# A change to a kernel

A Trainium2 kernel in Tile. Each change is traced through the code before it is run; then its result is given, and at the end why.

## The inputs

From the reference program:

~~~python
D_MODEL = 1024
BATCH = 1
SEQ = 1024
DEPTH = 1
DEC_BATCH = 1
DEC_SEQ = 1024
PAST_LEN = 128
GRID_W = 64
GLA_HEADS = 4
GLA_DK = 64
GLA_DV = 128
GLA_KEY = GLA_HEADS * GLA_DK
GLA_VAL = GLA_HEADS * GLA_DV
GLA_RANK = 16
GLA_TAU = 16.0
GLA_CHUNK = 64
POOL_GROUPS = 4
POOL_GC = 64
POOL_WIDTH = POOL_GROUPS * POOL_GC
POOL_WINDOWS = (2, 4, 8, 16)
NA_HEADS = 4
NA_HD = 64
NA_WIDTH = NA_HEADS * NA_HD
NA_WIN_R = 8
NA_WIN_C = 16
N_BRANCH = 3
D_FF = -(-8 * D_MODEL // (3 * 256)) * 256
DEEPNORM_ALPHA = (2 * DEPTH) ** 0.25
DEEPNORM_BETA = (8 * DEPTH) ** -0.25
LN_EPS = 1e-5
RMS_EPS = 1e-6
IN_SIZES = (GLA_KEY, GLA_KEY, GLA_VAL, GLA_VAL, 2 * GLA_RANK, POOL_WIDTH, 3 * NA_WIDTH, N_BRANCH * D_MODEL)
D_IN = sum(IN_SIZES)
IN_OFFSETS = [int(v) for v in np.cumsum(IN_SIZES)[:-1]]
kernel_name = 'hybrid_gla_pool_natten_encoder'
_first_inputs = setup_inputs
_narrow_inputs = setup_inputs
~~~

The reference program's inputs, by name, type and shape:

~~~text
x_prompt: float32 [1, 1024, 1024]
x_sample: float32 [1, 1024, 1024]
w_in: float32 [1, 1024, 5664]
gla_up_f: float32 [1, 16, 256]
gla_up_b: float32 [1, 16, 256]
gla_bias_f: float32 [1, 256]
gla_bias_b: float32 [1, 256]
gla_norm: float32 [1, 128]
pool_w: float32 [1, 4, 64, 64]
pool_scale: float32 [1, 256]
na_rpb: float32 [1, 4, 15, 31]
w_br_a: float32 [1, 512, 1024]
w_br_b: float32 [1, 256, 1024]
w_br_c: float32 [1, 256, 1024]
w_out: float32 [1, 1024, 1024]
ln1_g: float32 [1, 1024]
ln1_b: float32 [1, 1024]
w_gate: float32 [1, 1024, 2816]
w_up: float32 [1, 1024, 2816]
w_down: float32 [1, 2816, 1024]
ln2_g: float32 [1, 1024]
ln2_b: float32 [1, 1024]
~~~

## The kernel

This version passes the check below. Parts that the changes do not touch are left out, as marked.

~~~python
from collections import deque
import numpy as np
import concourse.bass as bass
import concourse.tile as tile
from concourse import mybir
F32 = mybir.dt.float32
F32R = mybir.dt.float32r
U32 = mybir.dt.uint32
AF = mybir.ActivationFunctionType
ALU = mybir.AluOpType
PSUM = bass.MemoryType.PSUM
DRAM = bass.MemoryType.DRAM
T = 1024
D = 1024
NK = 8
# ... lines 16 to 22 left out
MM512 = 0.227
# ... lines 24 to 30 left out
        self.hi, self.lo = hi, lo
class Side:
    def __init__(self):
        self.q = deque()
        self.after = deque()
        self.credit = 0.0
        self.rate = 0.0
    def flush(self):
        while self.after:
            self.after.popleft()[1]()
    def attach(self, steps, over_us):
        self.q.extend(steps)
        self.rate = len(self.q) / max(over_us, 1e-6)
        self.credit = 0.0
    def tick(self, us):
        self.flush()
        self.credit += us * self.rate
        while self.credit >= 1.0 and self.q:
            self.credit -= 1.0
            self.flush()
            self.q.popleft()()
    def drain(self):
        self.flush()
# ... lines 54 to 59 stand in the diff
        self.const, self.pgp, self.small, self.ps, self.dram = pools
        self.side = Side()
        self.order = []
        self.raws = []
        self.n_dma = 0
        self.n_prep = 0
        self.n_split = 0
        self.n_done = 0
        self.chunks = []
        self.pre = []
        self.outs = []
        self.nraw = NRAW
        self.kept = {}
    def page(self, name, dt=F32):
        return self.pgp.tile([128, 512], dt, tag="pg", name=name)
# ... lines 75 to 83 left out
    def split_psum(self, ps, hi, lo):
        self.nc.scalar.copy(hi, ps)
        self.nc.vector.tensor_tensor(out=lo, in0=ps, in1=hi, op=ALU.subtract)
    def unit(self, src, shape):
        _, a, b = shape
        per = max(1, 512 // b)
        raws = []
        for a0 in range(0, a, per):
            n = min(per, a - a0)
            for b0 in range(0, b, 512):
                w = min(512, b - b0)
                if isinstance(src, list):
# ... lines 96 to 101 left out
    def quartet_units(self, key, src):
# ... lines 103 to 105 left out
        if key in self.kept:
            d = self.kept[key]
            whole = {1: blocks[1, 1], 2: blocks[2, 1], 3: blocks[2, 2]}
            for j, i in enumerate(self.SUMS):
                whole[i] = d[:, j, :].rearrange("p (a b) -> p a b", a=n)
            return {i: dict(raws=[raw(whole[i])], one=True) for i in whole}
        d = self.keep(key)
# ... lines 113 to 116 left out
    def keep(self, key):
        self.kept[key] = self.dram.tile([128, 4, 512], F32, tag="t" + "_".join(map(str, key)), name="t" + "_".join(map(str, key)), bufs=1)
        return self.kept[key]
    def sum_steps(self, items):
        nc = self.nc
        steps, nop = [], lambda: None
        for j, (key, src) in enumerate(items):
            d, B = self.keep(key), {}
# ... lines 125 to 130 left out
            def sums(out, x, y, B=B, e=e):
                e.tensor_tensor(out=B[out], in0=B[x], in1=B[y], op=ALU.subtract)
            def store(B=B, d=d):
                for j, x in enumerate(((1, 1), (2, 2), (1, 2), (2, 1))):
                    nc.sync.dma_start(out=d[:, j, :], in_=B.pop(x))
            steps += [load, nop, nop, lambda f=sums: f((1, 1), (1, 2), (1, 1)), lambda f=sums: f((1, 2), (2, 2), (1, 2)),
                      lambda f=sums: f((2, 2), (2, 2), (1, 1)), lambda f=sums: f((2, 1), (2, 1), (2, 2)), nop, store]
# ... lines 138 to 140 left out
        for src, c0, n in r["src"]:
            self.nc.sync.dma_start(out=raw[:, :, c0:c0 + n], in_=src)
        r["raw"] = raw
    def split(self, src, shape=None, of=None):
        hi, lo = self.page("wh", F32R), self.page("wl", F32R)
        if shape is not None:
            n = shape * src.shape[2]
            hi, lo = (x[:, 0:n].rearrange("p (a b) -> p a b", a=shape) for x in (hi, lo))
        self.nc.scalar.copy(hi, src)
        self.side.after.append((of, lambda: self.nc.vector.tensor_tensor(out=lo, in0=src, in1=hi, op=ALU.subtract)))
        return hi, lo
    def prepare(self, u):
# ... lines 153 to 157 left out
        def comb(name, x, y):
            p = self.page("wt").rearrange("p (a b) -> p a b", a=a)
            self.nc.gpsimd.tensor_tensor(out=p, in0=x, in1=y, op=ALU.subtract)
# ... lines 161 to 195 left out
    def chunk(self, us, fn, units=(), ahead=AHEAD):
        self.chunks.append(dict(us=us, fn=fn, units=list(units), ahead=ahead))
    def hook(self, fn):
        self.chunk(0.0, fn)
    def run(self):
        order = []
        t = 0.0
        seen = set()
        for c in self.chunks:
            c["t"] = t
            for u in c["units"]:
                if id(u) not in seen:
                    seen.add(id(u))
                    u["t"] = t - u.get("lead", 0.0)
                    order.append(u)
            t += c["us"]
        order.sort(key=lambda u: u["t"])
        self.order = order
        known = {}
        for u in order:
# ... lines 216 to 222 left out
        for c in self.chunks:
            if c["us"]:
                self.side.flush()
                self.advance(c["t"] + c["us"] + c["ahead"])
                if any(u is x for u, _ in self.side.after for x in c["units"]):
                    self.side.flush()
            c["fn"]()
    def advance(self, upto):
        order = self.order
        while self.n_split < len(order) and order[self.n_split]["t"] <= upto:
            u = order[self.n_split]
# ... lines 234 to 238 left out
            while self.n_done < self.n_dma and not self.raws[self.n_done]["users"]:
                self.n_done += 1
        n = self.n_split
        while n < len(order) and order[n]["t"] <= upto + PREP:
# ... lines 243 to 245 left out
    def advance_prep(self, n):
        while self.n_prep < n:
            u = self.order[self.n_prep]
# ... lines 249 to 256 left out
    def fetch(self, n):
        while self.n_dma < n:
# ... lines 259 to 262 left out
    def const_gla(self):
# ... lines 264 to 269 left out
        for i, n in enumerate("fb"):
# ... lines 271 to 281 left out
        def fin():
            nc.scalar.copy(self.up, raw3)
            for p in (32, 96):
                sl = slice(p, p + 32)
                nc.vector.tensor_tensor(out=self.up[sl], in0=raw3[sl], in1=self.up[sl], op=ALU.subtract)
# ... lines 287 to 300 left out
    def const_misc(self):
# ... lines 302 to 305 left out
        for i, ws in enumerate(((2, 4), (8, 16))):
            for g, wd in enumerate(ws):
# ... lines 308 to 346 left out
            def f():
                b = self.bank("s")
                g = self.G[pr][hf][:, j0:j0 + 7, :]
                nc.tensor.matmul(b[:, 0:280], mt[:, 128:256], g.rearrange("p j c -> p (j c)"), start=True, stop=True)
                nc.vector.tensor_copy(g, b[:, 0:280].rearrange("p (j c) -> p j c", j=7))
                bc = lambda x: x.rearrange("p (o c) -> p o c", o=1).to_broadcast([128, 7, 40])
                nc.vector.copy_predicated(g, bc(outm[:, 40 * hf:40 * hf + 40]), bc(mt[:, 0:40]))
            return f
        return [mask] + [fin(0, hf, j0) for hf in range(2) for j0 in (0, 7)], [fin(1, hf, j0) for hf in range(2) for j0 in (0, 7)]
    def xload(self, s, half, st, hs=(0, 1)):
        for h in hs:
            for t in range(4 * half, 4 * half + 4):
                p = self.page("xs")
                self.nc.sync.dma_start(out=p, in_=self.xs[s][0, t * 128:(t + 1) * 128, h * 512:(h + 1) * 512])
                st[t, h] = p
    def xt_steps(self, S, half, st):
        def step(k):
            def f():
                b = self.bank("s")
                for i in range(4):
                    src = st[4 * half + i, k // 4][:, (k % 4) * 128:(k % 4) * 128 + 128]
                    self.nc.tensor.transpose(b[:, i * 128:(i + 1) * 128], src, self.ident)
                hi, lo = self.page("xTh", F32R), self.page("xTl", F32R)
                self.split_psum(b, hi, lo)
                S.xT[k][half] = Pair(hi, lo)
                return b
            return f
        steps = [step(k) for k in range(NK)]
        if half == 0:
            def whole(k):
                def f():
                    p = S.xT[k][0]
                    S.xf[k] = self.page("xf")
                    self.nc.gpsimd.tensor_tensor(out=S.xf[k], in0=p.hi, in1=p.lo, op=ALU.add)
                return f
            return steps, [whole(k) for k in (0, 4, 1, 5, 2, 6, 3, 7)]
        def two(k):
            def f():
# ... lines 385 to 423 stand in the diff
        return p.hi[:, c:c + 128], p.lo[:, c:c + 128]
    def w_cols(self, name, c0, n, k0=0, nk=NK):
        return self.ins[name][0, k0 * 128:(k0 + nk) * 128, c0:c0 + n].rearrange("(k p) c -> p k c", p=128)
    def fm_product(self, b, u, xT, th, last=True):
        for k in range(NK):
            p = xT[k][th]
            self.mm3(b, self.w(u, k, 0, 128), (p.hi, p.lo), k == 0, k == NK - 1)
            if k == 3 or (last and k == 7):
                self.side.tick(12 * MM512)
    def fm_unit(self, S, c0, evac):
        u = self.unit(self.w_cols("w_in", c0, 128), [128, NK, 128])
        for th in range(2):
            def f(th=th):
                b = self.bank("m")
                self.fm_product(b, u, S.xT, th, False)
                evac(b, th)
                self.side.tick(12 * MM512)
            self.chunk(24 * MM512, f, [u])
    def tm_block(self, S, c0, evac):
        us = [self.unit(self.w_cols("w_in", c0, 256, 4 * i, 4), [128, 4, 256]) for i in range(2)]
        def part(tp):
            def f():
                b = self.bank("m")
                for t in (2 * tp, 2 * tp + 1):
                    o = b[:, (t % 2) * 256:(t % 2) * 256 + 256]
                    for k in range(NK):
                        self.mm3(o, self.xt(S, k, t), self.w(us[k // 4], k % 4, 0, 256), k == 0, k == NK - 1)
                    if t % 2 == 0:
                        self.side.tick(12 * MM512)
                evac(b, tp)
                self.side.tick(12 * MM512)
            return f
        for tp in range(4):
            self.chunk(24 * MM512, part(tp), us)
    def cv_lr(self, S, first):
        nc = self.nc
        S.lrT = [None, None]
        S.cv = self.dram.tile([T, 256], F32, tag="cv", name="cv")
        banks = {}
        ks = ((0, 3), (3, 3), (6, 2))
# ... lines 464 to 471 stand in the diff
                u = self.unit([(src[:, O_CV:O_CV + 256].rearrange("(k p) c -> p k c", p=128), 0, 256),
                               (src[:, O_LR:O_LR + 32].rearrange("(k p) c -> p k c", p=128), 256, 32)], [128, n, 288])
                for j in range(2):
                    def f(i=i, j=j, k0=k0, n=n, u=u, hf=hf):
                        for t in (4 * hf + 2 * j, 4 * hf + 2 * j + 1):
                            if i == 0:
                                banks[t] = self.bank("m")
                            for kk in range(n):
                                k = k0 + kk
                                self.mm3(banks[t][:, 0:288], self.xt(S, k, t), self.w(u, kk, 0, 288), k == 0, k == NK - 1)
                            if i == 2:
                                self.cv_evac(S, banks.pop(t), t)
                        self.side.tick(2 * n * 3 * 0.123)
                    self.chunk(2 * n * 3 * 0.123, f, [u], 2.5)
    def cv_evac(self, S, b, t):
# ... lines 487 to 492 left out
        src = b[:, 256:288].rearrange("p (d r) -> p d r", d=2)
        nc.vector.tensor_copy(lr[:, :, 0:16], src)
        nc.vector.tensor_copy(lr[:, :, 32:48], src)
        nc.vector.tensor_tensor(out=lr[:, :, 16:32], in0=src, in1=lr[:, :, 0:16], op=ALU.subtract)
        if t % 2 == 0:
            S.cvs = self.page("cvs")
        nc.scalar.copy(S.cvs[:, (t % 2) * 256:(t % 2) * 256 + 256], b[:, 0:256])
# ... lines 500 to 502 left out
        if t % 4 == 3:
            lrp = S.lrp
            def step():
                b2 = self.bank("s")
                for i in range(4):
                    sl = slice(i * 128, i * 128 + 128)
                    nc.tensor.transpose(b2[:, sl], lrp[:, sl].bitcast(F32), self.ident)
                if h == 0:
                    S.lrT[0] = self.page("lrT", F32R)
                    S.lrT[1] = self.page("lrT", F32R)
                    nc.vector.memset(S.lrT[0][64:128, 0:1].bitcast(F32), 0.0)
                nc.scalar.copy(S.lrT[h][0:64, :], b2[0:64, :])
                nc.vector.tensor_copy(S.lrT[h][64:128, 1:512], b2[64:128, 0:511])
                if h == 0:
                    nc.vector.tensor_copy(S.lrT[1][64:128, 0:1], b2[64:128, 511:512])
            S.lr_steps.append(step)
    def z_steps(self, S, h):
        nc = self.nc
        st = {}
# ... lines 522 to 538 left out
        def z4(th):
            def f():
                a, t = st["a"][th], st["t"][th]
                v = self.page("zv")
                st.setdefault("v", []).append(v)
                v4 = v.rearrange("p (j l) -> p j l", j=4)
                nc.gpsimd.memset(v4[:, :, 63:64], 0.0)
                for j in range(4):
                    o = j * 128
                    nc.vector.tensor_tensor_scan(out=v[:, o + 64:o + 128], data0=a[:, o + 64:o + 128],
                                                 data1=t[:, o + 64:o + 128], initial=0.0, op0=ALU.add, op1=ALU.subtract)
                    r = slice(o + 63, o if o else 0, -1)
                    nc.vector.tensor_tensor_scan(out=self.rev(v, o, o + 63), data0=self.rev(t, o + 1, o + 64),
                                                 data1=self.rev(a, o + 1, o + 64), initial=0.0, op0=ALU.add, op1=ALU.subtract)
            return f
        def z5():
            c = self.tiny([128, 8], "zc")
            e = self.tiny([128, 8], "ze")
            for th in range(2):
                a, t, v = (x[th].rearrange("p (j l) -> p j l", j=4) for x in (st["a"], st["t"], st["v"]))
                cs = c[:, 4 * th:4 * th + 4].rearrange("p (j l) -> p j l", l=1)
                nc.vector.tensor_tensor(out=cs, in0=a[:, :, 0:1], in1=t[:, :, 0:1], op=ALU.subtract)
                nc.vector.tensor_tensor(out=cs, in0=cs, in1=v[:, :, 0:1], op=ALU.subtract)
# ... lines 562 to 575 left out
            st.clear()
        return [z1, z2, z3, z4(0), z4(1), z5]
    def rev(self, t, a, b):
        base = t[:, a:b]
        ap = [list(x) for x in base.ap]
# ... lines 581 to 602 left out
    def v_evac(self, S, pr):
        def f(b, tp):
            p = self.page("v")
            self.nc.scalar.copy(p, b)
            S.v[pr].append(p)
# ... lines 608 to 610 left out
        def f(b, tp):
            t = self.page("ogt")
            nc.scalar.activation(t, b, AF.Tanh, scale=0.5)
            nc.vector.scalar_tensor_tensor(out=t, in0=t, scalar=1.0, in1=b, op0=ALU.add, op1=ALU.mult)
            t4 = t.rearrange("p (i c) -> p i c", c=128)
            g = self.gn.rearrange("p (o c) -> p o c", o=1).to_broadcast([128, 4, 128])
            nc.gpsimd.tensor_tensor(out=t4, in0=t4, in1=g, op=ALU.mult)
            S.og[pr].append(t)
        return f
    def gla_steps(self, S, h):
        nc = self.nc
        pr, hi_ = h // 2, h % 2
        st = {}
# ... lines 624 to 626 left out
        def g1(b_):
            def f():
                b = self.bank("s")
                for j in range(4 * b_, 4 * b_ + 4):
                    nc.tensor.transpose(b[:, (j % 4) * 128:(j % 4) * 128 + 128], blk(S.k[h], j), self.ident)
                p = self.page("kt")
                nc.scalar.copy(p, b)
                st.setdefault("kt", []).append(p)
# ... lines 635 to 668 left out
            def f():
                bf = self.bank("s")
                bb = self.bank("s")
                for j in range(4 * b_, 4 * b_ + 4):
                    sl = slice((j % 4) * 128, (j % 4) * 128 + 128)
                    nc.tensor.matmul(bb[:, sl], blk(S.k[h], j)[64:128], blk(S.q[h], j)[64:128], start=True, stop=True)
                    nc.tensor.matmul(bf[:, sl], blk(S.k[h], j)[0:64], blk(S.q[h], j)[0:64], start=True, stop=True)
                a = self.page("at")
                v3 = lambda x: x.rearrange("p (j l) -> p j l", j=4)
                bc = lambda x: x.rearrange("p (o l) -> p o l", o=1).to_broadcast([128, 4, 128])
                nc.vector.tensor_tensor(out=v3(a), in0=v3(bb), in1=bc(self.w2), op=ALU.mult)
                nc.vector.copy_predicated(v3(a), bc(self.lt), v3(bf))
                st[("a", b_)] = a
            return f
        def g5(b_):
            def f():
                b = self.bank("s")
                a = st.pop(("a", b_))
                for j in range(4 * b_, 4 * b_ + 4):
                    sl = slice((j % 4) * 128, (j % 4) * 128 + 128)
                    nc.tensor.matmul(b[:, sl], a[:, sl], vv(j), start=True, stop=False)
                    nc.tensor.matmul(b[:, sl], blk(S.q[h], j), blk(st["s"], j), start=False, stop=True)
                ss = self.tiny([128, 4], "ss")
                y = self.page("y")
                for i in range(4):
                    sl = slice(i * 128, i * 128 + 128)
                    nc.scalar.activation(y[:, sl], b[:, sl], AF.Square, accum_out=ss[:, i:i + 1])
                nc.gpsimd.tensor_scalar(out=ss, in0=ss, scalar1=1.0 / 128, scalar2=RMS_EPS, op0=ALU.mult, op1=ALU.add)
                nc.gpsimd.tensor_tensor(out=ss, in0=ss, in1=self.mhalf[:, 0:4], op=ALU.pow)
                st[("o", b_)] = (b, ss, y)
            return f
        def g6(b_):
            def f():
                b, ss, y = st.pop(("o", b_))
                for i in range(4):
                    sl = slice(i * 128, i * 128 + 128)
                    nc.vector.scalar_tensor_tensor(out=y[:, sl], in0=b[:, sl], scalar=ss[:, i:i + 1], in1=og(4 * b_ + i),
                                                   op0=ALU.mult, op1=ALU.mult)
                S.ya_tok[h].append(y)
                if b_ == 1:
                    st.clear()
                    S.q[h] = S.k[h] = None
                    if hi_ == 1:
                        S.v[pr] = S.og[pr] = None
            return f
        return [g1(0), g1(1), g2(0), g2(1), g4(0), g3, g4(1), g5(0), g5(1), g6(0), g6(1)]
    def gla_y_steps(self, S):
        nc = self.nc
        S.ya = [[None, None] for _ in range(4)]
# ... lines 718 to 720 left out
                def f(h=h, th=th):
                    b = self.bank("s")
                    y = S.ya_tok[h][th]
                    for i in range(4):
                        sl = slice(i * 128, i * 128 + 128)
                        nc.tensor.transpose(b[:, sl], y[:, sl], self.ident)
                    S.ya_tok[h][th] = None
                    hi, lo = self.page("yah", F32R), self.page("yal", F32R)
                    self.split_psum(b, hi, lo)
                    S.ya[h][th] = Pair(hi, lo)
                steps.append(f)
        return steps
    def pin_evac(self, S, i):
        nc = self.nc
        def f(b, th):
            if th == 0:
                S.pseg[i] = [self.page("pseg") for _ in range(4)]
                nc.gpsimd.memset(S.pseg[i][0][:, 0:8], 0.0)
                nc.gpsimd.memset(S.pseg[i][3][:, 264:272], 0.0)
            t0 = 512 * th
            for g in range(4):
                lo, hi = max(256 * g - 8, t0), min(256 * g + 264, t0 + 512)
                if lo < hi:
                    c = lo - (256 * g - 8)
                    nc.scalar.copy(S.pseg[i][g][:, c:c + hi - lo], b[:, lo - t0:hi - t0])
        return f
    def pool_steps(self, S):
        nc = self.nc
        steps = []
        S.yb = [[None, None] for _ in range(2)]
        L = 272
        dm = {}
        for i in range(2):
            for g in range(4):
                def f(i=i, g=g):
# ... lines 756 to 773 left out
                    for s, t in src:
                        nc.vector.scalar_tensor_tensor(out=d[s, o:o + 256], in0=t[s, 8:264], scalar=self.rw[s, i:i + 1],
                                                       in1=p[s, 8:264], op0=ALU.mult, op1=ALU.subtract)
                        for edge, c, r in ((0, 8, 0), (3, 256, 8)):
                            if g == edge:
                                e = d[s, o + c - 8:o + c]
                                nc.vector.tensor_tensor(out=e, in0=t[s, c:c + 8], in1=self.rc[s, i, r:r + 8], op=ALU.mult)
                                nc.vector.tensor_tensor(out=e, in0=e, in1=p[s, c:c + 8], op=ALU.subtract)
                steps.append(f)
            for th in range(2):
                def f2(i=i, th=th):
# ... lines 785 to 789 left out
                    nc.vector.scalar_tensor_tensor(out=lo, in0=b, scalar=sc, in1=hi, op0=ALU.mult, op1=ALU.subtract)
# ... lines 791 to 794 left out
        def f(b, th):
            p = self.page("cq")
            self.nc.scalar.activation(p, b, AF.Copy, scale=-0.125)
            S.cq[pr].append(p)
        return f
    def ck_evac(self, S, pr):
        def f(b, th):
            hi, lo = self.page("ckh", F32R), self.page("ckl", F32R)
            self.split_psum(b, hi, lo)
            S.ck[pr].append(Pair(hi, lo))
# ... lines 805 to 807 left out
        S.cvh = []
# ... lines 809 to 813 left out
    def na_steps(self, S, pr):
        nc = self.nc
        st = {}
        S.yc[pr] = [None, None]
# ... lines 818 to 820 left out
        def load():
            slot, pages = 0, []
            st["v"] = {}
            for hf in range(2):
                for starts in ((0, 3, 6, 9), (12,), (2, 5, 8, 11), (4, 7, 10), (14,)):
                    n, keys = len(starts), 120 if starts[0] < 14 else 80
                    done = 0
                    while done < n:
# ... lines 829 to 840 left out
        def prep(g):
# ... lines 842 to 845 left out
            for i in range(2):
# ... lines 847 to 852 left out
                nc.gpsimd.tensor_tensor(out=lo, in0=x, in1=hi, op=ALU.subtract)
# ... lines 854 to 879 left out
        def transp(g):
            s = st.pop(("p", g))
            last = 120 if rows[g // 2] == 9 else 80
            b = self.bank("s")
            for i, n in enumerate((120, 120, last)):
                nc.tensor.transpose(b[0:n, i * 128:i * 128 + 128], s[:, i * 120:i * 120 + n], self.ident)
            p = self.page("pt")
            if last == 120:
                nc.scalar.copy(p[0:120, 0:384], b[0:120, 0:384])
            else:
                nc.scalar.copy(p[0:120, 0:256], b[0:120, 0:256])
                nc.scalar.copy(p[0:80, 256:384], b[0:80, 256:384])
            st["pt", g] = p
        def pv(g):
# ... lines 894 to 898 left out
            last = 120 if rows[rp] == 9 else 80
            for i, n in enumerate((120, 120, last)):
# ... lines 901 to 912 left out
            if g == 15:
                st.clear()
                S.cq[pr] = S.ck[pr] = None
        def step(g):
            def f():
                if g < 16:
                    score(g)
                    if g + 2 < 16:
                        prep(g + 2)
                if 0 <= g - 2 < 16:
                    transp(g - 2)
                if 0 <= g - 3 < 16:
                    pv(g - 3)
            return f
        return load, [lambda: (prep(0), prep(1))] + [step(g) for g in range(19)]
    def gates(self, S, brs):
# ... lines 929 to 936 left out
        def out(Q, c, src, b):
            p = self.page("gt") if b else src
            nc.scalar.activation(p, src, AF.Tanh, scale=0.5)
            self.side.after.append((None, lambda: nc.sync.dma_start(out=Q["d"][:, c % 10 - 1, c // 10 - 1, :], in_=p)))
# ... lines 941 to 944 left out
        def product(Q, i):
            def f():
                b, start = self.strassen_banks(Q, i)
                wh, wl = Q["ops"][i]["op"]
                for k in range(4):
                    self.mm3(b, (wh[:, k, :], wl[:, k, :]), S.gop[i][k], start and k == 0, k == 3, skip_group_check=True)
                    if k == 1:
                        self.side.tick(6 * MM512)
                Q["ops"][i].pop("op")
                if i == 1:
                    Q["s1"] = self.copy_out(b, "s1")
                elif i == 2:
                    add(Q, 11, "s1", Q.pop("Z"))
# ... lines 958 to 967 left out
                self.side.tick(6 * MM512)
            return f
        order = [(q, i) for i in (1, 2, 6, 5, 7, 4, 3) for q in (0, 1)]
        order += [x for x in self.product_order(len(qs)) if x not in order]
        for n, i in order:
            self.chunk(12 * MM512, product(qs[n], i), [qs[n]["ops"][i]], 5.0)
# ... lines 974 to 980 left out
        S.gt[br, f_, th] = t
# ... lines 982 to 1003 left out
            def f():
                g = self.bank("m")
                self.fm_product(g, ug, S.xT, th, False)
                m = self.page("gt")
                nc.scalar.activation(m, g, AF.Tanh, scale=0.5)
                self.side.tick(12 * MM512)
                gated(m, uc[f_], S.yc, th)
                S.m[f_][th] = m
                if (f_, th) == (NK - 1, 1):
                    S.yc = None
                    S.xT = [[None, None] for _ in range(NK)]
            self.chunk(30 * MM512, f, [ug, uc[f_][0]])
        def b(n, f_, th):
            def f():
                if n + 1 < len(tiles):
                    self.gate_load(S, 1, *tiles[n + 1])
                t, m = S.gt.pop((1, f_, th)), S.m[f_][th]
                gated(t, ub[f_], S.yb, th)
                nc.vector.tensor_tensor(out=m, in0=m, in1=t, op=ALU.add)
                if n == len(tiles) - 1:
                    S.yb = None
# ... lines 1025 to 1042 left out
            def f(n=n, f_=f_, th=th):
                if n + ahead < len(tiles):
                    self.gate_load(S, 0, *tiles[n + ahead])
                y = self.branch_product(ua[f_], S.ya, th)
                self.side.tick(12 * MM512)
                t, m = S.gt.pop((0, f_, th)), S.m[f_][th]
                nc.vector.scalar_tensor_tensor(out=t, in0=t, scalar=1.0, in1=y, op0=ALU.add, op1=ALU.mult)
                nc.vector.tensor_tensor(out=m, in0=m, in1=t, op=ALU.add)
                hi, lo = self.page("mh", F32R), self.page("ml", F32R)
                nc.scalar.activation(hi, m, AF.Copy, scale=0.5)
                self.side.after.append((None, lambda: nc.vector.scalar_tensor_tensor(
                    out=lo, in0=m, scalar=0.5, in1=hi, op0=ALU.mult, op1=ALU.subtract)))
                S.m[f_][th] = Pair(hi, lo)
                if n == len(tiles) - 1:
                    S.ya = None
                    self.side.flush()
            self.chunk(12 * MM512, f, [ua[f_][0]], 3.0)
    def spill(self, name, ys):
        nc, steps, back = self.nc, [], []
        for k in range(len(ys)):
            for th in range(2):
                d = self.dram.tile([128, 2, 512], F32, tag=f"{name}{k}{th}", name=f"{name}{k}{th}")
                def store(k=k, th=th, d=d):
                    y = ys[k][th]
                    for j, x in enumerate((y.hi, y.lo)):
# ... lines 1068 to 1071 left out
        def load():
            for k, th, d in back:
                y = ys[k][th] = Pair(self.page(name + "h", F32R), self.page(name + "l", F32R))
                for j, x in enumerate((y.hi, y.lo)):
                    nc.sync.dma_start(out=x.bitcast(F32), in_=d[:, j, :])
        return steps, load
    def wout(self, S, s):
        nc = self.nc
        S.acc = [[None, None] for _ in range(8)]
        S.x1f = {}
        S.xop = {i: [None] * 4 for i in range(1, 8)}
        S.x1e = self.dram.tile([T, D], F32, tag="x1e", name="x1e")
        self.hook(lambda: setattr(self, "nraw", NRAW))
        self.hook(lambda: self.ln_bcast([S], "ln1"))
        self.hook(lambda: self.side.attach(S.sums[1], 62.0))
# ... lines 1087 to 1092 left out
        for ch in range(2):
            us = []
            for i in range(4):
                src = self.ins["w_out"][0, i * 256:(i + 1) * 256, ch * 512:(ch + 1) * 512].rearrange("(k p) c -> p k c", p=128)
                us.append(self.unit(src, [128, 2, 512]))
                us[-1]["lead"] = (0.5 if ch else 0.1) * (3 - i) * 24 * MM512
            for t in range(8):
                def f(ch=ch, t=t, us=us):
# ... lines 1101 to 1105 left out
                    nc.sync.dma_start(out=a, in_=self.xs[s][0, t * 128:(t + 1) * 128, ch * 512:(ch + 1) * 512])
                    S.acc[t].append(a)
                    sl = slice(tt * 128, tt * 128 + 128)
                    for k in range(NK):
                        mp = S.m[k][th]
                        self.mm3(b, (mp.hi[:, sl], mp.lo[:, sl]), self.w(us[k // 2], k % 2, 0, 512), k == 0, k == NK - 1)
                        if k % 2 == 1:
                            self.side.tick(6 * MM512)
# ... lines 1114 to 1119 left out
                    if ch == 1 and t == 4:
                        self.side.attach([lambda k=k: self.x1_first(S, k) for k in range(NK)], 19.0)
                    if ch == 1 and t == 7:
                        self.side.drain()
                        S.late = [lambda: norm(7), lambda: spill(6), lambda: spill(7)]
                self.chunk(24 * MM512, f, us, 2.0)
    def ln_affine(self, S, t, mv, hs):
        nc = self.nc
        for h in hs:
            p = S.acc[t][h]
            nc.vector.scalar_tensor_tensor(out=p, in0=p, scalar=mv[:, 0:1], in1=S.ln[0][h], op0=ALU.subtract, op1=ALU.mult)
# ... lines 1131 to 1133 left out
    def ln_bcast(self, Ss, name):
        ln = []
        for S in Ss:
# ... lines 1137 to 1155 left out
        S.mv[t] = mv
    def x1_page(self, S, k, th):
# ... lines 1158 to 1163 left out
        nc.scalar.copy(x, b)
        S.x1f[k, th] = x
        return x
    def x1_operand(self, S, i, k, src):
        hi, lo = self.page("x1h", F32R), self.page("x1l", F32R)
        self.nc.scalar.copy(hi, src)
        self.side.after.append((None, lambda: self.nc.vector.tensor_tensor(out=lo, in0=src, in1=hi, op=ALU.subtract)))
        S.xop[i][k] = (hi, lo)
    def x1_first(self, S, k):
        self.x1_operand(S, 1 + k // 4, k % 4, self.x1_page(S, k, 0))
    def x1_second(self, S):
# ... lines 1175 to 1179 left out
        def s2(k):
            def g():
                a21, a22 = self.x1_page(S, k, 1), self.x1_page(S, k + 4, 1)
                tmp[1, k] = comb(self.nc.vector, a21, a22, ALU.add)
            return g
        def s2b(k):
            def g():
                tmp[2, k] = comb(self.nc.vector, tmp.pop((1, k)), f[k, 0], ALU.subtract)
                self.x1_operand(S, 6, k, tmp[2, k])
            return g
        def o7(k):
            def g():
                self.x1_operand(S, 7, k, comb(self.nc.vector, f.pop((k, 0)), f.pop((k, 1)), ALU.subtract))
# ... lines 1193 to 1197 left out
        def o3(k):
            def g():
                self.x1_operand(S, 3, k, comb(self.nc.vector, f.pop((k + 4, 0)), tmp.pop((2, k)), ALU.subtract))
            return g
        r = range(4)
        return [[g(k) for g in gs for k in r] for gs in ((s2, o5), (s2b,), (o7,), (o4,), (o3,))]
# ... lines 1204 to 1239 left out
    def copy_out(self, b, name):
        p = self.page(name)
        self.nc.scalar.copy(p, b)
# ... lines 1243 to 1248 left out
    def gate_up(self, S, x1_stages, at_end, end_us):
# ... lines 1250 to 1254 left out
        S.ad = [self.dram.tile([128, 4, 14, 128], F32, tag=f"a{p}", name=f"a{p}") for p in range(NP)]
        si = {}
        n0, n1 = 4, 2 * NP - 4
        def out(Q, c, src):
            if Q["gate"]:
                p = src if src is not Q.get("X") else self.page("si")
# ... lines 1261 to 1268 left out
        def product(n, Q, i):
            def f():
                b, start = self.strassen_banks(Q, i, "m" if i == 1 or n0 <= n < n1 else "s")
                wh, wl = Q["ops"][i]["op"]
                for k in range(4):
                    self.mm3(b, (wh[:, k, :], wl[:, k, :]), S.xop[i][k], start and k == 0, k == 3, skip_group_check=True)
                    if k == 1:
                        self.side.tick(6 * MM512)
                Q["ops"][i].pop("op")
                if i == 1:
                    Q["s1"] = self.copy_out(b, "s1")
                elif i == 2:
                    out(Q, 11, add(Q.pop("s1"), Q.pop("Z")))
# ... lines 1282 to 1292 left out
                if i == 3 and not Q["gate"]:
                    p = Q["p"]
                    over = 55.0 if p < 2 else 30.0 if p < NP - 2 else end_us
                    self.side.attach(self.a_steps(S, p, {c: si.pop((p, c)) for c in (11, 12, 21, 22)}), over)
                self.side.tick(6 * MM512)
# ... lines 1298 to 1300 left out
        def stage(i):
            def f():
                self.side.drain()
                if i == 0:
                    nop = lambda: None
                    self.side.attach([S.late.pop(0)] + [nop] * 6 + x1_stages[0] + [nop], 92 * MM512)
                elif i < 6:
                    self.side.attach(x1_stages[i - 1] + S.late, 46 * MM512)
                    S.late = []
            return f
        for j, (n, i) in enumerate(self.grouped_order(2 * NP)):
            if j < 28 and j % 4 == 0 and j != 4:
                self.hook(stage(j // 4))
            if n >= n1 and i != 5 and i != 3 and (n, i) == (n1 if i != 1 else n1 + 1, i):
                self.hook(lambda j=(1, 2, 6, 7, 4).index(i): at_end(j))
            if (n, i) == (n1, 5):
                self.hook(lambda: at_end(5))
            self.chunk(12 * MM512, product(n, qs[n], i), [qs[n]["ops"][i]], 5.0)
    def a_steps(self, S, p, a):
# ... lines 1320 to 1325 left out
        def sums(i):
            def f():
# ... lines 1328 to 1331 left out
                elif i == 6:
                    tmp[1] = comb(a[21], a[22], ALU.add)
                    src = tmp[2] = comb(tmp[1], a[11], ALU.subtract)
                elif i == 5:
                    src = tmp.pop(1)
                elif i == 7:
                    src = comb(a.pop(11), a.pop(21), ALU.subtract)
                elif i == 4:
                    src = a.pop(22)
                else:
                    src = comb(a.pop(12), tmp.pop(2), ALU.subtract)
# ... lines 1343 to 1345 left out
            def f():
                tmp["o", i] = self.split(tmp.pop(("s", i)))
            return f
        def store(i):
            def f():
                o = 2 * self.USE.index(i)
                for j, x in enumerate(tmp.pop(("o", i))):
                    nc.sync.dma_start(out=S.ad[p][:, :, o + j, :], in_=x.bitcast(F32).rearrange("p (t c) -> p t c", t=4))
            return f
        rounds = [[] for _ in range(10)]
        for j, i in enumerate(self.USE):
# ... lines 1357 to 1360 left out
    def down(self, Ss):
        nc = self.nc
        for S in Ss:
# ... lines 1364 to 1366 left out
        before = 24 * MM512
        for part in parts:
            ops = [self.quartet_units(("w_down", p), self.down_src(p)) for p in part]
            for j, i in enumerate(self.USE):
                for o in ops:
                    o[i]["lead"] = before * (7 - j) / 7
            before = MM512 * 60
            for s in range(len(Ss)):
                for t in range(4):
                    qs.append(dict(S=Ss[s], s=s, part=part, t=t, ops=ops, first=part is parts[0], last=part is parts[-1],
                                   end=s == len(Ss) - 1 and t == 3))
        for Q in qs:
            Q["a"] = [[None] * 4 for _ in Q["part"]]
            t, c = Q["t"], parts.index(Q["part"])
            Q["res"] = {1: [(t, 0), (t + 4, 1)], 2: [(t + 4, 0), (t, 1)]}.get(c, [])
        def load(Q, g):
            def f():
                S = Q["S"]
                for t, h in Q["res"][g:g + 1]:
                    p = S.res[t, h] = self.page("res")
                    nc.sync.dma_start(out=p, in_=S.x1e[t * 128:(t + 1) * 128, h * 512:(h + 1) * 512])
                n = 4 if g < 3 else 2
                for j, p in enumerate(Q["part"]):
                    pg = self.page("a", F32R)[:, 0:n * 128].rearrange("p (o c) -> p o c", o=n)
                    nc.sync.dma_start(out=pg.bitcast(F32), in_=S.ad[p][:, Q["t"], 4 * g:4 * g + n, :])
                    Q["a"][j][g] = pg
            return f
        def late(f=None):
            if pend:
                pend.popleft()()
            if f is not None:
                pend.append(f)
        pend = deque()
        def add(Q, t, h, b, e=None):
            S = Q["S"]
            a = S.acc[t][h]
            if a is None:
                S.acc[t][h] = b
                return
            if a is not b:
                (e or nc.vector).tensor_tensor(out=a, in0=a, in1=b, op=ALU.add)
            if (t, h) in S.res and e is None:
                nc.vector.scalar_tensor_tensor(out=a, in0=S.res.pop((t, h)), scalar=ALPHA, in1=a, op0=ALU.mult, op1=ALU.add)
        def product(Q, i):
            def f():
# ... lines 1412 to 1419 left out
                e = nc.vector if Q["last"] and Q["end"] else nc.gpsimd
                if i == 1:
                    s1 = self.copy_out(b, "s1")
                    if Q["first"]:
                        add(Q, t, 0, s1)
                    else:
                        Q["s1"] = s1
                elif i == 2:
                    add(Q, t, 0, Q.pop("Z"))
                    if "s1" in Q:
                        add(Q, t, 0, Q.pop("s1"), nc.vector)
# ... lines 1431 to 1445 left out
                elif i == 4:
# ... lines 1447 to 1451 left out
                    if Q["last"]:
                        self.finish(Q, t + 4)
                elif i == 3:
# ... lines 1455 to 1458 left out
                    if Q["last"]:
                        self.finish(Q, t)
                self.side.tick(3 * n * MM512)
            return f
        order = self.product_order(len(qs))
        loads, at, now = [], [], 0.0
        for n, i in order:
# ... lines 1466 to 1469 left out
            now += 3 * len(qs[n]["part"]) * MM512
        k, now = 0, 0.0
        while at[k] <= 9.0:
            self.pre.append(load(qs[loads[k][0]], loads[k][1]))
            k += 1
        for n, i in order:
            Q = qs[n]
            while k < len(loads) and at[k] <= now + 9.0:
                self.hook(load(qs[loads[k][0]], loads[k][1]))
                k += 1
            if Q["last"] and i == 1 and Q["t"] == 0 and Q["s"] == 0:
                self.hook(lambda: self.ln_bcast(Ss, "ln2"))
            self.chunk(3 * len(Q["part"]) * MM512, product(Q, i), [o[i] for o in Q["ops"]], 2.0)
            now += 3 * len(Q["part"]) * MM512
    def finish(self, Q, t):
        S, s = Q["S"], Q["s"]
# ... lines 1486 to 1493 left out
        if Q["end"]:
            self.side.drain()
# ... lines 1496 to 1500 left out
        else:
            a = self.held
            nop = lambda: None
            self.side.attach([a[0][0], steps[0]] + (self.outs or [nop] * 4) + [a[0][1], steps[1]], 40 * MM512)
            self.outs = a[1] + out
    def ln_affine_pre(self, S, t, halves):
        for h in halves:
            p = S.acc[t][h]
            self.nc.vector.scalar_tensor_tensor(out=p, in0=p, scalar=S.mv[t][:, 0:1], in1=S.ln[0][h],
                                                op0=ALU.subtract, op1=ALU.mult)
# ... lines 1511 to 1522 left out
    def build(self):
        Ss = [State() for _ in self.xs]
        for s, S in enumerate(Ss):
            self.sequence(Ss, s)
        self.down(Ss)
        self.run()
        self.side.drain()
    def start(self, S):
# ... lines 1531 to 1533 left out
        st = {}
# ... lines 1535 to 1540 left out
        first, whole = self.xt_steps(S, 0, st)
# ... lines 1542 to 1544 left out
        self.side.flush()
        for f in first[3:] + whole:
# ... lines 1547 to 1552 left out
        self.side.attach(self.xt_steps(S, 1, st), 11.0)
    def sequence(self, Ss, s):
        S, n, side, hook = Ss[s], len(self.xs), self.side, self.hook
        first, last = s == 0, s == n - 1
        if first:
            hook(lambda: self.start(S))
        self.cv_lr(S, first)
        nas = {}
        if first:
            items = [((n, p), self.gate_src(n, p)) for p in (0, 1, NP - 2, NP - 1) for n in ("w_gate", "w_up")]
            items += [(("w_down", p), self.down_src(p)) for p in (0, 1)]
        else:
            items = [(("w_down", p), self.down_src(p)) for p in range(2, NP)]
        S.sums = self.sum_steps(items[:5]), self.sum_steps(items[5:])
        def gates():
            self.nraw = NRAW
            while S.gop is None or S.gop[6][3] is None:
                side.q.popleft()()
            side.attach(S.lr_steps + (self.early + self.more if first else []) + S.sums[0], 130.0)
        hook(gates)
        self.gates(S, (1, 0))
        hook(side.drain)
        hook(lambda: setattr(self, "nraw", 4))
        hook(lambda: side.attach([f for z in zip(self.z_steps(S, 0), self.z_steps(S, 1)) for f in z], 26.0))
        self.fm_unit(S, O_CK, self.ck_evac(S, 0))
        def load_na(pr):
            load, nas[pr] = self.na_steps(S, pr)
            load()
        hook(lambda: (self.cv_halves(S), load_na(0)))
        self.fm_unit(S, O_CQ, self.cq_evac(S, 0))
        def na0():
            side.attach(nas[0] + (self.more2 if first else []), 52.0)
        hook(na0)
# ... lines 1586 to 1588 left out
        hook(lambda: load_na(1))
        self.fm_unit(S, O_CQ + 128, self.cq_evac(S, 1))
        def na1():
            side.drain()
            if first:
                self.const_misc()
            side.attach(nas[1], 52.0)
        hook(na1)
        self.fm_unit(S, O_K, self.qk_evac(S, 0, "k"))
        self.fm_unit(S, O_Q, self.qk_evac(S, 0, "q"))
        self.tm_block(S, O_OG, self.og_evac(S, 0))
        self.fm_unit(S, O_PIN + 128, self.pin_evac(S, 1))
        def gla(pr):
            a, b = self.gla_steps(S, 2 * pr), self.gla_steps(S, 2 * pr + 1)
            off, out = 5, []
            for i in range(len(a) + off):
                out += a[i:i + 1]
# ... lines 1606 to 1617 stand in the diff
        hook(g0)
        self.tm_block(S, O_V + 256, self.v_evac(S, 1))
        self.tm_block(S, O_OG + 256, self.og_evac(S, 1))
        def decays():
            while 3 not in S.ek:
# ... lines 1623 to 1631 stand in the diff
        self.branch_a(S)
        self.wout(S, s)
        st = {}
        def at_end(i):
            if last:
                if i == 5:
                    for f in self.pre:
                        f()
                return
            if i == 1:
                self.xload(s + 1, 0, st)
            elif i == 2:
                side.drain()
                steps, st["whole"] = self.xt_steps(Ss[s + 1], 0, st)
                side.attach(steps, 90 * MM512)
            elif i == 3:
# ... lines 1648 to 1662 stand in the diff
        self.lr_steps = []
        self.c2, self.eq, self.ek = {}, {}, {}
        self.q = [[] for _ in range(4)]
        self.k = [[] for _ in range(4)]
        self.v = [[], []]
        self.og = [[], []]
        self.ya_tok = [[] for _ in range(4)]
        self.pseg = [None, None]
        self.cq = [[], []]
        self.ck = [[], []]
        self.yc = [None, None]
        self.m = [[None, None] for _ in range(NK)]
        self.xf, self.xs, self.gd, self.gt, self.gop = {}, {}, {}, {}, None
        self.mv, self.bst = {}, {}
def encoder_kernel(tc, ins, xs, ys):
    with tc.tile_pool(name="const", bufs=1) as const, tc.tile_pool(name="pg", bufs=NPAGES) as pgp, \
            tc.tile_pool(name="small", bufs=4) as small, \
            tc.tile_pool(name="ps", bufs=4, space=PSUM) as ps, tc.tile_pool(name="dr", bufs=2, space=DRAM) as dram:
        with tc.manual_schedule():
            Kernel(tc, ins, xs, ys, (const, pgp, small, ps, dram)).build()
def shape_constants():
# ... lines 1684 to 1694 left out
    for g, w in enumerate((2, 4, 8, 16)):
# ... lines 1696 to 1719 left out
~~~

## The check

Each version is built for the chip and then run in the instruction-level simulator with its race detector on. The run must end, and the outputs must be finite and agree with the reference within bounds. A version can fail by a data race, a semaphore race, a deadlock, NaN or inf, wrong values, a read of memory that it has not written, or a refusal by the build. The simulator fills memory that was never written with NaN and refuses most reads of bytes that still belong to an earlier tile. Tile gives a tile its slot at its first write; tiles of one tag take their slots in the order in which the code first writes them, while other ready work may be reordered; a deadlock over slots is found when the kernel is built.

## Change 1, to the kernel above

~~~diff
--- before.py
+++ after.py
@@ -54,6 +54,9 @@
         while self.q:
             self.q.popleft()()
             self.flush()
+def mix(*lists):
+    keyed = [((i + 0.5) / len(l), j, f) for j, l in enumerate(lists) for i, f in enumerate(l)]
+    return [f for _, _, f in sorted(keyed, key=lambda x: x[:2])]
 class Kernel:
     def __init__(self, tc, ins, xs, ys, pools):
         self.tc, self.nc, self.ins, self.xs, self.ys = tc, tc.nc, ins, xs, ys
@@ -385,39 +388,35 @@
                 a, b = steps[k](), steps[k + 4]()
                 S.xs[3, k] = self.page("xs3")
                 self.nc.vector.tensor_tensor(out=S.xs[3, k], in0=S.xf[k], in1=a, op=ALU.subtract)
-                S.xs[1, k] = self.page("xs1")
-                self.nc.scalar.copy(S.xs[1, k], a)
-                self.nc.vector.tensor_tensor(out=S.xs[1, k], in0=S.xs[1, k], in1=b, op=ALU.add)
+                S.xs[2, k] = self.page("xs2")
+                self.nc.vector.tensor_tensor(out=S.xs[2, k], in0=b, in1=S.xs[3, k], op=ALU.subtract)
             return f
         return [two(k) for k in range(4)]
     def xop_steps(self, S):
         nc, ve = self.nc, self.nc.vector
         S.gop = {i: [None] * 4 for i in range(1, 8)}
-        def operand(i, k, src):
-            hi, lo = self.page("xsh", F32R), self.page("xsl", F32R)
-            nc.scalar.copy(hi, src)
-            self.side.after.append((None, lambda: ve.tensor_tensor(out=lo, in0=src, in1=hi, op=ALU.subtract)))
-            S.gop[i][k] = (hi, lo)
-        def s2(k):
-            def f():
-                S.xs[2, k] = self.page("xs2")
-                ve.tensor_tensor(out=S.xs[2, k], in0=S.xs[1, k], in1=S.xf[k], op=ALU.subtract)
-                operand(6, k, S.xs[2, k])
-            return f
+        def operand(i, j):
+            def f(k):
+                src = S.xs.pop((j, k))
+                hi, lo = self.page("xsh", F32R), self.page("xsl", F32R)
+                nc.scalar.copy(hi, src)
+                self.side.after.append((None, lambda: ve.tensor_tensor(out=lo, in0=src, in1=hi, op=ALU.subtract)))
+                S.gop[i][k] = (hi, lo)
+            return f
+        def s1(k):
+            d = S.xs[1, k] = S.xf.pop(k)
+            ve.tensor_tensor(out=d, in0=d, in1=S.xs[2, k], op=ALU.add)
         def s4(k):
-            def f():
-                S.xf.pop(k)
-                d = S.xf.pop(k + 4)
-                ve.tensor_tensor(out=d, in0=d, in1=S.xs.pop((2, k)), op=ALU.subtract)
-                operand(3, k, d)
-            return f
-        def plain():
+            d = S.xs[4, k] = S.xf.pop(k + 4)
+            ve.tensor_tensor(out=d, in0=d, in1=S.xs[2, k], op=ALU.subtract)
+        def plain(_):
             for k in range(4):
                 for i, p in ((1, S.xT[k][0]), (2, S.xT[k + 4][0]), (4, S.xT[k + 4][1])):
                     S.gop[i][k] = (p.hi, p.lo)
-        r = range(4)
-        return ([plain] + [s2(k) for k in r] + [lambda k=k: operand(5, k, S.xs.pop((1, k))) for k in r]
-                + [lambda k=k: operand(7, k, S.xs.pop((3, k))) for k in r] + [s4(k) for k in r])
+        c6, c5, c7, c3 = operand(6, 2), operand(5, 1), operand(7, 3), operand(3, 4)
+        order = [(plain, 0)] + [(s1, 0), (s4, 0)] + [x for k in range(3) for x in ((c6, k), (s1, k + 1), (s4, k + 1))] + [(c6, 3)]
+        order += [(f, k) for f in (c5, c7, c3) for k in range(4)]
+        return [lambda f=f, k=k: f(k) for f, k in order]
     def xt(self, S, k, t):
         p = S.xT[k][t // 4]
         c = (t % 4) * 128
@@ -464,8 +463,9 @@
         for hf in range(2):
             if hf:
                 def sums():
-                    self.side.drain()
-                    self.side.attach(self.xop_steps(S), 30.0)
+                    while S.xT[NK - 1][1] is None:
+                        self.side.q.popleft()()
+                    self.side.attach(self.xop_steps(S), 32.0)
                 self.hook(sums)
             for i, (k0, n) in enumerate(ks):
                 src = self.ins["w_in"][0, k0 * 128:(k0 + n) * 128, :]
@@ -1606,12 +1606,10 @@
                 if i >= off:
                     out.append(b[i - off])
             return out
-        def mix(*lists):
-            keyed = [((i + 0.5) / len(l), j, f) for j, l in enumerate(lists) for i, f in enumerate(l)]
-            return [f for _, _, f in sorted(keyed, key=lambda x: x[:2])]
         def g0():
             side.drain()
-            a, p = gla(0), self.pool_steps(S)
+            a, p, nop = gla(0), self.pool_steps(S), lambda: None
+            p = p[0:4] + [p[6], p[4], p[7], p[5], p[8], p[9], nop, nop, p[10], nop, p[11]]
             (y, S.yc_back), (yb, S.yb_back) = self.spill("yc", S.yc), self.spill("yb", S.yb)
             z = [f for z in zip(self.z_steps(S, 2), self.z_steps(S, 3)) for f in z]
             side.attach(mix(a[0:4], y) + mix(a[4:15], z) + mix(a[15:], p + yb), 74.0)
@@ -1623,9 +1621,9 @@
                 side.q.popleft()()
         hook(decays)
         self.fm_unit(S, O_K + 128, self.qk_evac(S, 1, "k"))
+        hook(lambda: S.yc_back())
         self.fm_unit(S, O_Q + 128, self.qk_evac(S, 1, "q"))
         hook(side.drain)
-        hook(lambda: S.yc_back())
         hook(lambda: side.attach(gla(1) + self.gla_y_steps(S), 112.0))
         self.branches_cb(S)
         hook(side.drain)
@@ -1648,15 +1646,20 @@
                 self.xload(s + 1, 1, st)
             elif i == 4:
                 side.drain()
-                side.attach(st["whole"] + self.xt_steps(Ss[s + 1], 1, st), 90 * MM512)
+                side.attach(st["whole"], 60 * MM512)
         self.gate_up(S, self.x1_second(S), at_end, 60.0 if last else 24.0)
         if last:
             hook(lambda: setattr(self, "nraw", 5))
             hook(lambda: [S.__setattr__("acc", [[None, None] for _ in range(8)]) for S in Ss])
-        def whole():
-            while not last and Ss[s + 1].xT[NK - 1][1] is None:
-                side.q.popleft()()
-        hook(whole)
+        def second_half():
+            if not last:
+                while 3 not in Ss[s + 1].xf:
+                    side.q.popleft()()
+                a, b = list(side.q), self.xt_steps(Ss[s + 1], 1, st)
+                side.q.clear()
+                n = len(b) + len(a[:8])
+                side.attach(mix(a[:8], b) + a[8:], 15.0 * (len(a) + len(b)) / n)
+        hook(second_half)
 class State:
     def __init__(self):
         self.xT = [[None, None] for _ in range(NK)]
~~~

### Trace

1. The diff, in order.
- `mix` moves from inside `sequence` to module level.
- `two(k)` stops making `xs[1,k]`; it makes page `xs2` from PSUM bank `b` and `xs[3,k]`.
- `xop_steps` has 25 steps instead of 17. `s1` and `s4` work in place on `xf` pages; operands 6, 5, 7, 3 pop `xs` keys 2, 1, 3, 4.
- The `sums` hook of `cv_lr` replaces `side.drain()` with a loop that pops until `S.xT[7][1]` is set, and spreads over 32.0.
- `g0` permutes the pool steps and adds three nops.
- `S.yc_back()` moves ahead of the `O_Q + 128` unit.
- `at_end(4)` attaches only `whole`. A new hook `second_half` mixes the half-1 transposes with the first 8 queued steps and puts the rest behind.

2. Arithmetic of the operands. With A11 = `xf[k]`, A12 = `xf[k+4]`, A21 = `a`, A22 = `b`: `xs3` = A11-A21 and `xs2` = A22-A11+A21, which equals the old S1-A11. `s1` gives A11+xs2 = A21+A22, and `s4` gives A12-xs2. All four match the old values. Each `tensor_tensor` has at most one PSUM input, within the Trainium skill's PSUM limit of one per VectorE instruction.

3. Order inside `xop_steps`. Could `c6` pop `xs[2,k]` before `s1(k)` or `s4(k)` reads it? The list is plain, s1 0, s4 0, c6 0, s1 1, s4 1, c6 1, and so on to s1 3, s4 3, c6 3. Each `c6` follows both readers. `c5`, `c7` and `c3` come last with keys 1, 3, 4, all set. The closure is safe through `lambda f=f, k=k`. Twelve steps remain after `gop[6][3]`, as before, and no extra `xs2` page is allocated there.

4. Pool permutation. The indices 0-3, 6, 4, 7, 5, 8, 9, 10, 11 cover all twelve. `p[6]` now precedes `p[4]`, so the key of `dm` matters; those lines are left out. `p[4]` follows 0-3, `p[10]` and `p[11]` follow 6-9, and `yb` still follows all of `p`.

5. Early `yc_back`. Can a reload precede a store? `mix(a[0:4], y)` stands wholly before `mix(a[4:15], z)`, and `decays` pops until `3 in S.ek`, which the z steps set. All `yc` stores have been issued by then, and Tile orders the DRAM tile's read after its write. Eight pages are live one unit longer; the page total cannot be formed from the printed lines.

6. `second_half`, names. `whole` runs in the order 0,4,1,5,2,6,3,7, so when 3 is in `xf` only `whole(7)` may remain, and it is the first element of `a`; `s4(3)` needs it much later. `st` holds the half-1 pages from `at_end(3)`. The hf=0 part of `cv_lr` reads only `xT[k][0]`, and hf=1 comes after `sums`. No missing name.

7. What else sits in the queue? In `product`, `i == 3 and not Q["gate"]` attaches `a_steps`, for the last two p over `end_us` = 24.0 in a sequence that is not last. `split` inside `a_steps` is deferred: `self.side.after.append((of, lambda: ...tensor_tensor(out=lo, ...)))`. The later `store` step issues `nc.sync.dma_start(... in_=x.bitcast(F32)...)` on hi and on that `lo`. The write of `lo` is issued only by `flush`. `tick` flushes before each pop and `drain` after each pop, whereas the pop loops call only `side.q.popleft()()`. Hooks have `us` = 0, so `run` does not flush for them either.

8. Was this closed before? The old `sums` hook called `self.side.drain()`, which emptied the queue with flushes, so the `gates` loop met only `xop_steps`; these defer `lo` but store nothing. With the drain removed, `a_steps` can survive into that loop. How many?

9. Counting for a second sequence (`D_FF` = 2816; pages `[128, 4, 14, 128]` suggest NP = 11). One `a_steps` has 7 operands with sum, split and store, about 21 steps. The last two p are attached near the end, three products of 12*0.227 = 2.7 us apart at 21/24 per us, so roughly 35 steps stand in the queue at `second_half`. There `n` = 4+8 = 12, and the rate becomes 12/15 = 0.8 per us.

10. The hf=0 chunks last 2*(2*8*3*0.123) = 11.8 us, so about 9 steps are popped. In the mix order b3 is the 11th, and `sums` pops about two more. Left: `a[7]` and about 27 of `a[8:]`. Adding 25 gives about 53 over 32 us, 1.66 per us; hf=1 takes 11.8 us, so about 19 go. Some nine `a_steps` remain in front of the last `xop` steps.

11. `gates` then runs `while S.gop is None or S.gop[6][3] is None: side.q.popleft()()`. FIFO order makes it pass through all those `a_steps`. Ten rounds for seven operands put a store at most three rounds behind its sum, so the tail of nine holds at least one late split with its own store. Between them nothing flushes, and the DMA of `lo` is issued ahead of the subtraction that writes `lo`.

12. Could something else write `lo`? It is a fresh `self.page("wl", F32R)` whose only writer is the deferred lambda. Tile derives dependences from the order traced, so the DMA sees a page with no writer yet. The exact round layout is left out; a flush among the unseen lines is not shown.

13. Does a second sequence exist? The printed lines do not give `len(self.xs)`. `tc.tile_pool(name="dr", bufs=2, ...)`, the `x1e` and `a{p}` tiles kept until `down(Ss)`, and the branch for non-first items all point to two. With one, `second_half` does nothing, the first `sums` meets only transposes, and this fault vanishes.

14. Weighing. The operand arithmetic, the `yc` reload and the names close; the `dm` key stays unseen. The strongest finding is the removed drain: a deferred `lo` write can be overtaken by its store in the unflushed `gates` loop. The forecast is a read of a page not yet written; a pass would rest on too few `a_steps` surviving or on a single sequence.

Verdict before the run: it reads memory that it has not written, or goes out of bounds (chance of passing: 36 in 100).

### Result

The version read memory that it had not written, or went out of bounds.

~~~text
RuntimeError: Attempt to read data for sbuf tensor wl_12345 (id: 2084) accessed memory that's potentially conflicting with
  - wh_12182 (line 77, 
~~~

## Trying a fix

Steps 7 and 11 found it. wl_12345 is likely the `lo` page whose deferred subtraction an unflushed pop loop let its store overtake; its bytes still belong to wh_12182, allocated at line 77. The message is cut there. Each pop loop, `sums` included, has to flush before popping, as `tick` does.

~~~diff
--- before.py
+++ after.py
@@ -465,4 +465,5 @@
                 def sums():
                     while S.xT[NK - 1][1] is None:
+                        self.side.flush()
                         self.side.q.popleft()()
                     self.side.attach(self.xop_steps(S), 32.0)
@@ -1568,4 +1569,5 @@
             self.nraw = NRAW
             while S.gop is None or S.gop[6][3] is None:
+                side.flush()
                 side.q.popleft()()
             side.attach(S.lr_steps + (self.early + self.more if first else []) + S.sums[0], 130.0)
@@ -1619,4 +1621,5 @@
         def decays():
             while 3 not in S.ek:
+                side.flush()
                 side.q.popleft()()
         hook(decays)
@@ -1655,4 +1658,5 @@
             if not last:
                 while 3 not in Ss[s + 1].xf:
+                    side.flush()
                     side.q.popleft()()
                 a, b = list(side.q), self.xt_steps(Ss[s + 1], 1, st)
~~~

With a flush before every pop, the subtraction that a split step defers is issued before the next step, so its store follows a written `lo`. The flush adds no pages and only moves deferred work earlier. The remaining risk is that `a_steps` now survive into the next sequence and hold pages there. The page total cannot be formed from the printed lines, but a pass is more likely. Chance of passing: 80 in 100.

The patched version passed the check.

The run confirms that the four flushes together suffice; the patched version was not run on a chip. The patch cures the fault: a deferred write of `lo` is issued before the next popped step. It keeps the whole change and gives up no printed overlap. Which loop failed was not tested, and the hunk in `decays`, where no deferred split with a queued store is shown, is not proven needed. Nor is the hunk in `second_half`, whose loop pops only `whole` steps, which defer nothing. A deadlock over slots did not appear.

## Why change 1 failed

The deciding rule follows from the code, and the message fits it: a deferred write has to be issued before any step that reads its page. Before the change the `self.side.drain()` in `sums` kept `a_steps` out of the `gates` loop. A chip would be harmed: in traced order nothing writes `lo` before the store, so stale bytes would go to `S.ad` and into the down product.

The trace in hindsight. The forecast was right. Steps 7, 8 and 11 decided it, and steps 7 and 8 hold. The counts of steps 9 and 10 rest on the left-out round layout and on an NP inferred from `D_FF`; the runs do not confirm them, nor that `gates` rather than `sums` was the loop. The runs bear out step 13's inference: a store from surviving `a_steps` needs a second sequence. Step 4's unseen `dm` key is not to blame, since the patched version keeps that permutation and passes.

To carry over. When a change drops a drain or keeps queued steps alive longer, check each loop that pops the queue directly for the flush that issues deferred writes, and look for a queued step that reads what an earlier step only deferred.
